# Two-layer modulated transformer trunk: attention, gated convolution and MLPs

A Trainium2 kernel in raw Bass, and a series of changes to it. Each change is traced through the code, then its result is given.

The kernel streams weight chunks from DRAM through `raw` buffers, splits each into a high and a low float32r part, and lets PE form three products per row into PSUM banks 0 to 3. The sync queue issues those loads, ACT and DVE make the splits, and DVE takes the finished groups at `W_TAIL` out of PSUM, scales them by the gate rows and adds them to `res`, followed by a layer norm. Modulation tiles are accumulated in `mod_acc` between weight chunks, and `sum_mod` runs on PE for each block listed in `SUMS_AFTER`, behind the chunk named there. Every hand-over between engines, and also between dependent DVE instructions, is a semaphore count such as `raw_used`, `chunk_mult`, `banks_free`, `half_mult` or `ln_stat`.

## The inputs

The reference program's inputs, by name, type and shape:

~~~text
x: float32 [1, 256, 2048]
c: float32 [1, 2048]
mod_w: float32 [2, 2048, 12288]
mod_b: float32 [2, 12288]
ln_g: float32 [2, 2, 2048]
ln_b: float32 [2, 2, 2048]
attn_w_qkv: float32 [1, 2048, 6144]
attn_w_o: float32 [1, 2048, 2048]
conv_w_in: float32 [1, 2048, 6144]
conv_w: float32 [1, 3, 2048]
conv_b: float32 [1, 2048]
conv_w_out: float32 [1, 2048, 2048]
mlp_w1: float32 [2, 2048, 8192]
mlp_b1: float32 [2, 8192]
mlp_w2: float32 [2, 8192, 2048]
mlp_b2: float32 [2, 2048]
~~~

## The kernel

This version passes the check below. Parts that the changes do not touch are left out, as marked.

~~~python
from contextlib import ExitStack
import numpy as np
import concourse.bass as bass
from concourse import mybir
F32 = mybir.dt.float32
F32R = mybir.dt.float32r
ALU = mybir.AluOpType
ACT = mybir.ActivationFunctionType
P = 128
CREDIT_RAW = 8
CREDIT_SPLIT = 4
CREDIT_BANKS = 2
CREDIT_STAGE = 2
SHIFT_M, SCALE_M, GATE_M, SHIFT_F, SCALE_F, GATE_F = range(6)
UNITS = 6
def build_trunk(nc, x, c, mod_w, mod_b, ln_g, ln_b, attn_w_qkv, attn_w_o,
                conv_w_in, conv_w, conv_b, conv_w_out, mlp_w1, mlp_b1, mlp_w2, mlp_b2, out):
    _, T, D = x.shape
    DEPTH = mod_w.shape[0]
    FF = mlp_w1.shape[2]
    KT = D // P
    TT = T // P
    HEADS = KT
    GC = 512
    GT = GC // P
    NCH = 8
    CK = KT // NCH
    NG = D // GC
    FC = FF // D
    SLOTS = 4
    SPARES = 2
    HELD = SLOTS + SPARES
    ALPHA = (2.0 * DEPTH) ** 0.25
    EPS = 1e-5
    ZSCALE = float(P) ** -0.5
    LNS = 2 * DEPTH
    assert DEPTH == 2 and T == 2 * P and KT == 16 and conv_w.shape[1] == 3
    W_O = 3 * NG
    W_MLP = [W_O + NG, 0]
    W_CIN = W_MLP[0] + 2 * NG * FC
    W_COUT = W_CIN + 3 * NG
    W_MLP[1] = W_COUT + NG
    W_END = W_MLP[1] + 2 * NG * FC
    W_TAIL = [W_O, W_CIN - NG, W_COUT, W_END - NG]
    N_CHUNKS = W_END * NCH
    S_CONV = NG * FC
    S_MLP = [0, S_CONV + 2 * NG]
    U_MLP = [0, NG * FC + 3 * NG]
    U_CIN = NG * FC
    UNIT_GROUPS = ([W_MLP[0] + f * 2 * NG + g for f in range(FC) for g in range(NG)]
                   + [W_CIN + i for i in range(3 * NG)]
                   + [W_MLP[1] + f * 2 * NG + g for f in range(FC) for g in range(NG)])
    QUADS = P // 32
    SWAP_DMAS = 16 * QUADS
    QUARTERS = KT // GT
    PART_CH = GT // CK
    QK, QKV = 2 * NG, 3 * NG
    LEADING = 6
    VISITS = ([(0, g, (0,)) for g in range(LEADING)] + [(0, g, (1,)) for g in range(LEADING)]
              + [(0, g, (0, 1)) for g in range(LEADING, QKV)]
              + [(r, g, (0, 1)) for r in range(1, QUARTERS) for g in range(QKV)])
    CHUNKS = [(v, jj) for v, (_, _, jjs) in enumerate(VISITS) for jj in jjs]
    LAST_CHUNK = {v: n for n, (v, _) in enumerate(CHUNKS)}
    N_VISITS = len(VISITS)
    QC = QKV * PART_CH
    BANK0 = N_VISITS - W_O
    def goes_on(v):
        return LEADING <= v < 2 * LEADING or QKV + LEADING <= v < N_VISITS
    MODT = UNITS * KT
    RING = 5
    WIDE = 2 * GC
    WT = WIDE // P
    HALVES = D // WIDE
    UNIT_ORDER = [GATE_M, SHIFT_F, SCALE_F, GATE_F, UNITS + SHIFT_M, UNITS + SCALE_M, UNITS + SHIFT_F,
                  UNITS + SCALE_F, UNITS + GATE_M, UNITS + GATE_F]
    GATES = [GATE_M, GATE_F, UNITS + GATE_M, UNITS + GATE_F]
    STARTS = QUARTERS + 1
    N_BLOCKS = STARTS + HALVES * len(UNIT_ORDER)
    PAIRS = KT // 2
    START_TILES = 2 * PAIRS
    PART_OPS = 2 * PAIRS + 1
    def start_tiles(b):
        return slice(b * GT // 2, (b + 1) * GT // 2) if b < 2 else slice((b - 1) * GT, b * GT)
    def unit_of(b):
        return UNIT_ORDER[(b - STARTS) // HALVES], (b - STARTS) % HALVES
    def block_of(unit, half=HALVES - 1):
        return STARTS + HALVES * UNIT_ORDER.index(unit) + half
    TURNED = STARTS + HALVES * UNIT_ORDER.index(GATE_F)
    def is_gate(b):
        return b >= STARTS and unit_of(b)[0] in GATES
    def previous_gate(b):
        return max(i for i in range(b) if is_gate(i))
    def gates_split(b):
        return sum(is_gate(i) for i in range(b + 1))
    def reduced(b):
        return sum(not is_gate(i) for i in range(2, b + 1))
    def gates_turned(b):
        return sum(is_gate(i) for i in range(TURNED, b + 1))
    def mods_written(b):
        return 2 * STARTS + sum(not is_gate(i) for i in range(STARTS, b + 1))
    def chained(i):
        if i < START_TILES:
            return i // PAIRS * PART_OPS + 2 * (i % PAIRS + 1)
        return 2 * PART_OPS + i - START_TILES + 1
    def tile_loaded(i):
        return 16 * sum(2 if s < START_TILES else 1 for s in range(i % RING, i + 1, RING))
    def block_chained(b):
        return PART_OPS * (b + 1) if b < 2 else chained(KT * b - 1)
    AHEAD = 4
    N_O, N_HEADS, N_MLP0 = W_O * NCH, W_O * NCH + SLOTS, W_MLP[0] * NCH
    FIRST_STEP = LEADING
    TILES_FIRST = START_TILES
    X_LOAD, X_TURN = 9, 14
    HEAD_TILES = {s: 1 for s in range(3, 16) if s != 13} | {16: 2, 17: 2, 18: 1}
    N_HEAD_TILES = sum(HEAD_TILES.values())
    SCORES_AT = {N_O - 10: 0, N_O - 7: 1, N_O - 2: 2}
    SOFT_AT = {N_O - 5: 0, N_O - 1: 1, N_O + SLOTS - 1: 2}
    SOFTPLUS_AT = {N_O - 3: 0, N_O - 1: 1, N_O + 2: 2}
    HEADS_BLOCK, HEADS_SUM, HEADS_WRITE = 8, 12, 13
    SUMS_AFTER = {18: 2, 38: 3, 52: 4, 69: 5, 82: 6, 92: 7, N_HEADS + 6: 9, N_HEADS + 21: 10}
    WRITE_AFTER = {20: 2, 42: 3, 56: 4, 73: 5, 86: 6, 96: 7, N_HEADS + 10: 9, N_HEADS + 27: 10}
    TWO_TILES = (10, 13, 16, 18, 30, 36, 42, 48, 54, 60, 66, 71, 76, 81, 86, 90)
    NO_TILES = (19, 20, 21, 22, 23)
    def start_tile(n):
        return PAIRS + (n - 1) * PAIRS // (LEADING - 1)
    def tiles_early(n):
        if n < N_O:
            return 0 if n <= FIRST_STEP or n in NO_TILES else 2 if n in TWO_TILES else 1
        return int(n < N_HEADS + 23)
    TURN_BEHIND = {5: (0,), 6: (1,), 7: (2, 3)}
    H_HIGH_ORDER = [(0, 0), (0, 1), (0, 2), (1, 0), (1, 1), (0, 3), (1, 2), (1, 3)]
    H_LOW_ORDER = [(0, 0), (0, 1), (1, 0), (0, 2), (1, 1), (0, 3), (1, 2), (1, 3)]
    def h_highs(n, t, q):
        return n * TT * NG + H_HIGH_ORDER.index((t, q)) + 1
    def h_lows(n, t, q):
        return n * TT * NG + H_LOW_ORDER.index((t, q)) + 1
    def room_for_tiles(n):
        w, j = divmod(n - SLOTS, NCH)
        if w == W_MLP[0] + 1 or w == W_CIN + 1 or w == W_MLP[1] + 1 or W_CIN + NG <= w < W_COUT and j not in (1, 3, 5):
            return 0
        return int(w not in UNIT_GROUPS or W_CIN <= w < W_COUT or j < NCH - 3)
# ... lines 142 to 153 left out
    TILES_OF = [tiles_early(n) for n in range(N_MLP0)]
    TURN_AT, PART_AT, FOLD_AT, MOD_AT, LINE_AT, ROW_AT = {}, {}, {}, {}, {}, {}
# ... lines 156 to 176 left out
    GATE_AT = {n: b for n, b in SUMS_AFTER.items() if is_gate(b)}
    TILE_AT = [TILES_FIRST]
# ... lines 179 to 181 left out
    V_C, V_MODB, V_LNG = 0, KT, KT + DEPTH * MODT
    V_LNB = V_LNG + LNS * KT
    V_CW = V_LNB + LNS * KT
    V_CB = V_CW + 3 * KT
    V_B1 = V_CB + KT
    V_ALL = V_B1 + DEPTH * FF // P
    ctx = ExitStack()
    with ctx:
        def sb(name, shape, dt=F32):
            return ctx.enter_context(nc.sbuf_tensor(name, shape, dt))
        def sem(name):
            return ctx.enter_context(nc.semaphore(name))
        with ExitStack() as early:
            q_t = early.enter_context(nc.sbuf_tensor("q_t", [P, KT, T], F32))
            k_t = early.enter_context(nc.sbuf_tensor("k_t", [P, KT, T], F32))
            v_tok = early.enter_context(nc.sbuf_tensor("v_tok", [P, TT, D], F32))
            early.enter_context(nc.sbuf_tensor("under_res", [P, TT, D], F32))
        with ExitStack() as early:
            early.enter_context(nc.sbuf_tensor("under_hid", [P, 2, KT, T], F32R))
            spare_high = early.enter_context(nc.sbuf_tensor("spare_high", [P, SPARES, CK, GC], F32R))
            spare_low = early.enter_context(nc.sbuf_tensor("spare_low", [P, SPARES, CK, GC], F32R))
# ... lines 203 to 215 left out
        with ExitStack() as before_tails:
            masked = before_tails.enter_context(nc.sbuf_tensor("masked", [P, P], F32R))
        gated = sb("gated", [P, GT, T + 2])
        ZC = T + P
# ... lines 220 to 222 left out
        with ExitStack() as before_mlp:
            gate_high = before_mlp.enter_context(nc.sbuf_tensor("gate_high", [P, WIDE], F32R))
        turned_parts = sb("turned_parts", [P, WIDE])
        with ExitStack() as before_heads:
            gate_low = before_heads.enter_context(nc.sbuf_tensor("gate_low", [P, WIDE], F32R))
# ... lines 228 to 247 left out
        BY_PE, BY_POOL = (0,), (1,)
        root_diag = stage[:, 0, 0, 0:P]
        bank = [ctx.enter_context(nc.psum_tensor(f"bank{i}", [P, 512], F32)) for i in range(8)]
# ... lines 251 to 255 left out
        def turned_sums(b):
            return bank[4], bank[1 if b == HEADS_BLOCK else 7]
        c_ps = bank[5][:, 0:KT]
        def start_ps(v):
            return bank[2 * (v % 2)], bank[2 * (v % 2) + 1]
        def x_in_ps(k):
            return bank[5 + k % GT // 2][:, T * (k % 2):T * (k % 2 + 1)]
        def h0_pieces(b):
            if b == 0:
                return [(slice(k, k + 1), stage[:, 0, k:k + 1]) for k in range(GT // 2)]
            return [(start_tiles(b), stage[:, 0, GT // 2:GT] if b == 1 else stage[:, (b - 1) % 2])]
        H0_PIECES = [sum(len(h0_pieces(i)) for i in range(b + 1)) for b in range(STARTS)]
        LEAD = 3
        STEPS = HEADS + 3
        MASK = 2.0 ** 100
        c_in = sem("c_in")
        c_turned = sem("c_turned")
        small_in = sem("small_in")
        x_in = sem("x_in")
        gate_in = sem("gate_in")
        rows_in = sem("rows_in")
        y_in = sem("y_in")
        consts = sem("consts")
        raw_in = [sem(f"raw_in{j}") for j in range(NCH)]
        mod_in = [sem(f"mod_in{r}") for r in range(RING)]
        raw_used = sem("raw_used")
        high_done = sem("high_done")
        chunk_mult = sem("chunk_mult")
        banks_free = sem("banks_free")
        parts_out = sem("parts_out")
        post_done = sem("post_done")
        half_mult = sem("half_mult")
        swapped = sem("swapped")
        y_copied = sem("y_copied")
        lifted = sem("lifted")
        pads = sem("pads")
        hidden_high = sem("hidden_high")
        squared = sem("squared")
        mod_chain = sem("mod_chain")
        gate_upper = sem("gate_upper")
        gate_split = sem("gate_split")
        mod_sums = sem("mod_sums")
        mod_reduced = sem("mod_reduced")
        mod_done = sem("mod_done")
        gate_done = sem("gate_done")
        biases_in = sem("biases_in")
        mod_turned = sem("mod_turned")
        parts_summed = sem("parts_summed")
# ... lines 304 to 349 left out
        def flat(t):
            return t.rearrange("p k t -> p (k t)")
# ... lines 352 to 354 left out
        END = W_END - NG + NG - 1
        LAST = [w + NG - 1 for w in W_TAIL[:LNS - 1]]
        FIRST = [w + NG for w in W_TAIL[:LNS - 1]]
        def slot_of(n):
            w, j = divmod(n, NCH)
            if w in LAST and j >= SLOTS:
                return j if j < HELD else j - HELD
            if w in FIRST and j < SLOTS:
                return j + SPARES
            return n % SLOTS
        def free_after(n):
# ... lines 366 to 372 left out
            return n - SLOTS
        def chunk_slots(n):
            if n // NCH == END and n % NCH < SLOTS:
                halves = [t[:, :, :].rearrange("p k t -> p (k t)").rearrange("p (s c n) -> p s c n", s=SLOTS, c=CK)
                          for t in (h_high, h_low)]
                return halves[0][:, n % SLOTS], halves[1][:, n % SLOTS]
            slot = slot_of(n)
            if slot >= SLOTS:
                return spare_high[:, slot - SLOTS], spare_low[:, slot - SLOTS]
            return w_high[:, slot], w_low[:, slot]
# ... lines 383 to 385 left out
        gate_lines = nc.dram_tensor("gate_lines", (HALVES * (len(GATES) - 1), WIDE), F32, kind="Internal").ap()
        scaled = flat(gated[:, :, :])[:, 0:TT * GC].rearrange("p (t n) -> p t n", t=TT)
        def by_quads(t):
            return flat(t).rearrange("p (n a s) -> p n a s", a=QUADS, s=32)
        feat = flat(stage[:, 1]).rearrange("p (a n s) -> p n a s", a=QUADS, s=32)
        def feat_of(m):
            return feat_quads[:, :, m * T // QUADS:(m + 1) * T // QUADS]
        def turned_h(q):
            return sig_rows[:, q * GC:(q + 1) * GC].rearrange("p (m t) -> p m t", m=GT)
        def cols(g):
            return slice(g * GC, (g + 1) * GC)
        def toks(t):
            return slice(t * P, (t + 1) * P)
        block = ctx.enter_context(nc.Block())
        @block.sync
        def _(sp_):
# ... lines 402 to 415 left out
            def load_chunk(n):
# ... lines 417 to 421 left out
                else:
                    rows, k0, col = weights(n // NCH)
                    k = k0 + CK * (n % NCH)
                    src = rows[:, k:k + CK, col:col + GC]
                sp_.wait_ge(raw_used, n + 1)
                sp_.dma_start(raw[:, n % NCH, :, :], src).then_inc(raw_in[n % NCH], 16)
            def load_tiles(i0, i1):
                for i in range(i0, i1):
# ... lines 430 to 438 left out
                    elif b < QUARTERS:
                        sp_.dma_start(mod_raw[:, i % RING, :].rearrange("p (a n) -> p a n", a=2),
                                      mod_units[:, k, 0:2, b * GC:(b + 1) * GC]).then_inc(mod_in[i % RING], 16)
                    else:
                        unit, half = unit_of(b + 1)
# ... lines 444 to 475 left out
            def fold_sums(b):
                i = b - TURNED
                sp_.wait_ge(parts_summed, i + 1)
                if i:
                    sp_.wait_ge(fold_used, i)
                for a in range(QUADS):
                    sp_.dma_start(folded[:, a, :], part_sums[32 * a:32 * (a + 1)]).then_inc(fold_in, 16)
            def write_line(b):
                i = gates_turned(b) - 1
                sp_.wait_ge(gate_formed, i + 1)
                sp_.dma_start(gate_lines[i].rearrange("(q m) -> q m", m=WT), gate_cols[:, :]).then_inc(line_out, 16)
            def load_row(b):
                i = gates_turned(b) - 1
                sp_.wait_ge(line_out, 16 * (i + 1))
                sp_.wait_ge(banks_free, BANK0 + CREDIT_BANKS + W_TAIL[i // HALVES] + NG)
                sp_.dma_start(gate_row[:, i % HALVES * WIDE:(i % HALVES + 1) * WIDE],
                              gate_lines[i].partition_broadcast(P)).then_inc(gate_rows, 16)
# ... lines 493 to 536 left out
            def step(ins):
                n_coef[0] += 1
                ins.then_inc(coefs, 1)
                pool.wait_ge(coefs, n_coef[0])
# ... lines 541 to 564 left out
        COEF_DONE = [4 * (n + 1) for n in range(LNS - 1)]
# ... lines 566 to 597 left out
            def load_rows(n, g_dst, b_dst):
                act.dma_start(g_dst, ln_g[n // 2, n % 2].partition_broadcast(P)).then_inc(rows_in, 16)
                act.dma_start(b_dst, ln_b[n // 2, n % 2].partition_broadcast(P)).then_inc(rows_in, 16)
            def load_y(layer, t):
                act.dma_start(y_tok[:, t, :], mlp_b2[layer].partition_broadcast(P)).then_inc(y_in, 16)
            def load_later(n, g):
                if n % 2 == 0 and g == 2:
                    load_y(n // 2, 0)
# ... lines 606 to 633 left out
            def visit_banks(v):
                r, g, _ = VISITS[v]
                if g >= QK:
                    rows = v_tok[:, :, cols(g - QK)]
                    return [(start_ps(v)[t][:, :], rows[:, t, :]) for t in range(TT)]
                rows = flat((q_t, k_t)[g // NG][:, g % NG * GT:(g % NG + 1) * GT, :])
                return [(start_ps(v)[b][:, :], rows[:, b * 2 * T:(b + 1) * 2 * T]) for b in range(2)]
            def take_out(v):
                act.wait_ge(chunk_mult, LAST_CHUNK[v] + 1 + CREDIT_SPLIT)
                r, g, _ = VISITS[v]
                for src, dst in visit_banks(v):
                    ins = act.activation(dst, src, ACT.Copy,
                                         scale=ZSCALE if r == QUARTERS - 1 and g < NG else 1.0)
                ins.then_inc(parts_out if goes_on(v + 2) else banks_free, 1)
            def put_back(v):
                act.wait_ge(parts_out, sum(goes_on(u) for u in range(2, v + 1)))
                for dst, src in visit_banks(v):
                    ins = act.activation(dst, src, ACT.Copy)
                ins.then_inc(banks_free, 1)
# ... lines 653 to 661 left out
            def attend(a):
                act.wait_ge(att_cum, a + 1)
                if a >= 3:
                    act.wait_ge(att_o, a - 2)
                act.activation(probs[:, a % 3, :], z_ps[a][:, 0:ZC], ACT.Exp).then_inc(att_a, 1)
# ... lines 667 to 686 left out
            def output_high(o):
                act.wait_ge(att_o, o + 1)
                act.activation(h_high[:, o, :], o_ps[o % 2], ACT.Copy).then_inc(att_hi, 1)
# ... lines 690 to 709 left out
            def make_h_high(n, t, q):
                act.wait_ge(x_free, (n * TT + t) * NG + q + 1)
                act.activation(h_high[:, q * GT:(q + 1) * GT, toks(t)], turned_h(q), ACT.Copy).then_inc(h_high_done, 1)
            def make_both(n, t, q):
                make_h(n, t, q)
                make_h_high(n, t, q)
            def root(n, t):
                i = n * TT + t
                var, r = roots[:, t, 0:1], roots[:, t, 1:2]
                act.wait_ge(ln_chain, 5 * i + 2)
                act.activation(r, var, ACT.Ln).then_inc(root_act, 1)
                act.wait_ge(root_act, 2 * i + 1)
                act.activation(r, r, ACT.Exp, scale=-0.5).then_inc(root_act, 1)
# ... lines 723 to 757 left out
            def hidden_group(layer, f, g, late):
                highs(f * (2 * NG) + g + W_MLP[layer], late, SLOTS if f or g else NCH, NCH - 1)
            def last_turned(layer, f):
                turned_hidden(layer, f, NG - 1)
                if f == 0:
                    load_y(layer, 1)
# ... lines 764 to 789 left out
            def turned_conv(i):
                act.wait_ge(swapped, SWAP_DMAS * (U_CIN + i + 1))
                act.activation(by_quads(y[:, i * GT:(i + 1) * GT, :]), feat, ACT.Copy).then_inc(y_copied, 1)
# ... lines 793 to 807 left out
        def _(dve):
# ... lines 809 to 846 left out
            def write_block(b):
# ... lines 848 to 853 left out
                if b < STARTS:
# ... lines 855 to 857 left out
                    for part, unit in ((0, SHIFT_M), (1, SCALE_M)):
                        t = unit * KT + ks.start
                        dve.tensor_tensor(mod[:, t:t + n], (sums if b > 1 else mod_ps)[:, n * part:n * (part + 1)],
                                          vec[:, V_MODB + t:V_MODB + t + n], ALU.add).then_inc(mod_done, 1)
                    dve.wait_ge(mod_done, 2 * (b + 1))
                    dve.tensor_scalar(coef0[:, ks], mod[:, t:t + n], 1.0, 1.0, ALU.add, ALU.mult
# ... lines 864 to 866 left out
                if is_gate(b):
                    dve.wait_ge(gate_in, 16 * (GATES.index(unit) + 1))
                    for i in range(2):
                        row = gate_row[:, half * WIDE + i * GC:half * WIDE + (i + 1) * GC]
                        dve.tensor_tensor(row, row, gate_ps[i][:, :], ALU.add).then_inc(gate_done, 1)
                    return
                t = unit * KT + half * WT
                dve.tensor_tensor(mod[:, t:t + WT], sums[:, 0:WT], vec[:, V_MODB + t:V_MODB + t + WT],
                                  ALU.add).then_inc(mod_done, 1)
            def turn_sums(b):
                cols_ = mod_acc[:, b % 2, :]
# ... lines 878 to 884 left out
            def sum_parts(b):
                dve.wait_ge(mod_turned, b - TURNED + 1)
                dve.tensor_reduce(part_sums[:, :], turned_parts[:, :].rearrange("p (n j) -> p n j", j=32),
                                  mybir.AxisListType.X, ALU.add).then_inc(parts_summed, 1)
            def finish_sums(b):
                i = b - TURNED
                unit, half = unit_of(b)
                dve.wait_ge(fold_in, 16 * QUADS * (i + 1))
                dve.tensor_reduce(sums[:, 0:WT], folded[:, :, :].rearrange("p a m -> p m a"),
                                  mybir.AxisListType.X, ALU.add).then_inc(fold_used, 1)
                dve.wait_ge(fold_used, i + 1)
                if is_gate(b):
# ... lines 897 to 899 left out
                    dve.tensor_tensor(gate_cols[:, :], sums[:, 0:WT], gate_bias[:, GATES.index(unit) - 1, half],
                                      ALU.add).then_inc(gate_formed, 1)
                    return
                t = unit * KT + half * WT
                dve.tensor_tensor(mod[:, t:t + WT], sums[:, 0:WT], vec[:, V_MODB + t:V_MODB + t + WT],
                                  ALU.add).then_inc(mod_done, 1)
            def gate_ready(n):
                if n:
                    dve.wait_ge(gate_rows, 16 * HALVES * n)
                else:
                    dve.wait_ge(gate_done, 2 * HALVES)
            def low_h0(b):
                pieces = h0_pieces(b)
                for i, (ks, rows) in enumerate(pieces):
                    dve.wait_ge(h0_high, H0_PIECES[b] - len(pieces) + i + 1)
                    dve.tensor_tensor(h_low[:, ks, :], rows, h_high[:, ks, :].bitcast(F32), ALU.subtract
                                      ).then_inc(h0_done, 1)
            def low(n):
                dve.wait_ge(high_done, n + 1)
                high, low_ = chunk_slots(n)
                dve.tensor_tensor(low_, raw[:, n % NCH], high.bitcast(F32), ALU.subtract).then_inc(raw_used, 1)
            def step(n):
                low(n)
# ... lines 923 to 959 left out
            def softplus(s):
                dve.wait_ge(att_l, s + 1)
                if s >= 3:
                    dve.wait_ge(att_cum, s - 2)
                dve.scalar_tensor_tensor(out=sp[s % 3], in0=z_ps[s][:, 0:ZC], scalar=0.0,
                                         in1=soft[s % 2], op0=ALU.max, op1=ALU.add).then_inc(att_sp, 1)
            for n in range(LEADING + 2, N_O + SLOTS):
                step(n)
# ... lines 968 to 970 left out
            for s in range(LEAD, STEPS + 1):
# ... lines 972 to 981 left out
                head_tile += HEAD_TILES.get(s, 0)
            def take(n, g, t):
                w = W_TAIL[n] + g
                if g == NG - 1 and t == 0:
                    dve.wait_ge(half_mult, n + 1)
                else:
                    dve.wait_ge(chunk_mult, w * NCH + CREDIT_SPLIT + NCH)
                gate_ready(n)
                ins = dve.scalar_tensor_tensor(out=scaled[:, t, :], in0=gate_row[:, cols(g)], scalar=1.0,
                                               in1=bank[2 * (g % 2) + t][:, :], op0=ALU.add, op1=ALU.mult)
                if t == 0:
                    ins.then_inc(ln_tmp, 1)
                    dve.wait_ge(ln_tmp, n * NG + g + 1)
                else:
                    ins.then_inc(banks_free, 1)
                    dve.wait_ge(banks_free, BANK0 + CREDIT_BANKS + w + 1)
                rows = res[:, t, cols(g)]
                if n % 2 == 0:
                    ins = dve.scalar_tensor_tensor(out=rows, in0=rows, scalar=ALPHA, in1=scaled[:, t, :],
                                                   op0=ALU.mult, op1=ALU.add)
                else:
                    ins = dve.tensor_tensor(rows, rows, scaled[:, t, :], ALU.add)
                ins.then_inc(ln_res, 1)
                dve.wait_ge(ln_res, (n * NG + g) * TT + t + 1)
                dve.bn_stats(stats[:, t, g, :], rows).then_inc(ln_stat, 1)
            def take_both(n, g):
                for t in range(TT):
                    take(n, g, t)
            def variance(n, t):
                first = 5 * (n * TT + t)
                dve.wait_ge(ln_stat, (n + 1) * NG * TT - (TT - 1 - t))
                dve.bn_aggr(moments[:, t, :], stats[:, t].rearrange("p g s -> p (g s)")).then_inc(ln_chain, 1)
                dve.wait_ge(ln_chain, first + 1)
                dve.tensor_scalar(roots[:, t, 0:1], moments[:, t, 1:2], EPS, 1.0, ALU.add, ALU.mult
                                  ).then_inc(ln_chain, 1)
                dve.wait_ge(ln_chain, first + 2)
            def newton(n, t):
                first = 5 * (n * TT + t)
                var, r, a = (roots[:, t, i:i + 1] for i in range(3))
                dve.wait_ge(root_act, 2 * (n * TT + t + 1))
                dve.scalar_tensor_tensor(out=a, in0=r, scalar=r, in1=var, op0=ALU.mult, op1=ALU.mult
                                         ).then_inc(ln_chain, 1)
                dve.wait_ge(ln_chain, first + 3)
                dve.tensor_scalar(a, a, -0.5, 1.5, ALU.mult, ALU.add).then_inc(ln_chain, 1)
                dve.wait_ge(ln_chain, first + 4)
                dve.tensor_tensor(r, r, a, ALU.mult).then_inc(ln_chain, 1)
                dve.wait_ge(ln_chain, first + 5)
            def normalise(n, t, q):
                dve.tensor_scalar(res[:, t, cols(q)], res[:, t, cols(q)], moments[:, t, 0:1], roots[:, t, 1:2],
                                  ALU.subtract, ALU.mult).then_inc(xn_done, 1)
            def low_h(n, t, q):
                dve.wait_ge(h_high_done, h_highs(n, t, q))
                hs = slice(q * GT, (q + 1) * GT)
                dve.tensor_tensor(h_low[:, hs, toks(t)], turned_h(q), h_high[:, hs, toks(t)].bitcast(F32),
                                  ALU.subtract).then_inc(h_done, 1)
# ... lines 1037 to 1086 left out
            def turn_quads(u):
                w = UNIT_GROUPS[u]
                if u:
                    dve.wait_ge(swapped, SWAP_DMAS * u)
                dve.wait_ge(chunk_mult, w * NCH + CREDIT_SPLIT + NCH)
                for t in range(TT):
                    ins = dve.transpose(turned_quads.rearrange("p c (m t s) -> p t m c s", m=GT, t=TT)[:, t],
                                        bank[2 * (u % 2) + t][:, :].rearrange("p (m s c) -> p m c s", m=GT, c=QUADS))
                ins.then_inc(banks_free, 1)
            def turned_hidden(layer, f, g):
                dve.wait_ge(hidden_high, f * NG + g + layer * NG * FC + 1)
                high = hid_high[:, g * GT:(g + 1) * GT, :].bitcast(F32)
                dve.tensor_tensor(by_quads(hid_low[:, g * GT:(g + 1) * GT, :]), feat, by_quads(high), ALU.subtract
                                  ).then_inc(post_done, 1)
# ... lines 1101 to 1120 left out
            def down_group(layer, f, g):
                w = f * (2 * NG) + g + W_MLP[layer] + NG
                steps(w, None, None if g else lambda: turned_hidden(layer, f, NG - 1), SLOTS + 2)
                dve.wait_ge(y_in, 16 * TT * (layer + 1))
                dve.wait_ge(chunk_mult, w * NCH + CREDIT_SPLIT + NCH)
                for t in range(TT):
                    yt = y_tok[:, t, cols(g)]
# ... lines 1128 to 1138 left out
            def turned_conv(i):
# ... lines 1140 to 1145 left out
                if i >= 2 * NG:
                    hg = hid_high[:, g * GT:(g + 1) * GT, :]
                    dve.tensor_tensor(feat, feat, by_quads(y[:, g * GT:(g + 1) * GT, :]), ALU.mult).then_inc(conv_c, 1)
                    dve.wait_ge(conv_c, g * 2 + 1)
                    dve.tensor_copy(by_quads(hg), feat).then_inc(conv_c, 1)
# ... lines 1151 to 1164 left out
                for tap in (2, 1, 0):
                    for m in range(GT):
# ... lines 1167 to 1171 left out
                        if tap == 2:
                            dve.tensor_scalar(yt, src, vec[:, at:at + 1], vec[:, cb:cb + 1], ALU.mult,
                                              ALU.add).then_inc(conv_step, 1)
                        else:
                            ins = dve.scalar_tensor_tensor(out=yt, in0=src, scalar=vec[:, at:at + 1], in1=yt,
                                                           op0=ALU.mult, op1=ALU.add)
                            if tap == 1:
                                ins.then_inc(conv_step, 1)
                ins.then_inc(post_done, 1)
            for i in range(3 * NG):
                steps(W_CIN + i, None, (lambda: turned_conv(i - 1)) if i else None, SLOTS + 2,
                      (lambda k: residual(1, k)) if i == 1 else None, SLOTS if i else NCH)
                turn_quads(U_CIN + i)
            tail(2, lambda: turned_conv(3 * NG - 1))
            mlp(1)
            n = LNS - 1
            dve.wait_ge(rows_in, 32 * LNS)
            for t in range(TT):
                if t:
                    take(n, NG - 1, t)
                variance(n, t)
                mean, r = moments[:, t, 0:1], roots[:, t, 1:2]
                for q in range(NG):
                    rows = res[:, t, cols(q)]
                    dve.scalar_tensor_tensor(out=rows, in0=rows, scalar=mean, in1=g_last[:, cols(q)],
                                             op0=ALU.subtract, op1=ALU.mult).then_inc(out_mean, 1)
                    if q == 0:
                        newton(n, t)
                    if t == TT - 1 and q in BY_PE + BY_POOL:
                        continue
                    dve.wait_ge(out_mean, t * NG + q + 1)
                    dve.scalar_tensor_tensor(out=rows, in0=rows, scalar=r, in1=b_last[:, cols(q)],
                                             op0=ALU.mult, op1=ALU.add).then_inc(out_done, 1)
        @block.tensor
        def _(pe):
            pe.nop().then_inc(chunk_mult, CREDIT_SPLIT)
            pe.wait_ge(consts, 5)
            pe.wait_ge(c_in, 16)
# ... lines 1210 to 1213 left out
            for b, n in enumerate(rows):
                dst = bank[7 if b < 3 else 6]
                pe.transpose(dst[:, at[b]:at[b] + n], vrow[0:n, b, :], ident[0:n, 0:n]).then_inc(turned, 1)
            def turn_x(q):
                pe.wait_ge(x_in, 32 if q else 16)
# ... lines 1219 to 1227 left out
            turn_x(0)
            def feature_row(dsts, k, wh, wl, first, last):
                for m in range(GT):
                    c = slice(m * P, (m + 1) * P)
# ... lines 1232 to 1237 left out
                return ins
            def token_row(par, t, k, wh, wl, high, low, first, last):
                dst, c = bank[2 * par + t][:, :], slice(t * P, (t + 1) * P)
                pe.matmul(dst, high[:, k, c], wh, start=first, stop=False, skip_group_check=True)
                pe.matmul(dst, high[:, k, c], wl, start=False, stop=False, skip_group_check=True)
                return pe.matmul(dst, low[:, k, c], wh, start=False, stop=last, skip_group_check=True)
            def token_high(par, t, k, wh, wl, high):
                dst, c = bank[2 * par + t][:, :], slice(t * P, (t + 1) * P)
                pe.matmul(dst, high[:, k, c], wh, start=False, stop=False, skip_group_check=True)
                pe.matmul(dst, high[:, k, c], wl, start=False, stop=False, skip_group_check=True)
            def token_low(par, t, k, wh, low):
                return pe.matmul(bank[2 * par + t][:, :], low[:, k, t * P:(t + 1) * P], wh, start=False,
                                 stop=k == KT - 1, skip_group_check=True)
# ... lines 1251 to 1269 left out
            def sum_after(n):
                if n in SUMS_AFTER:
                    sum_mod(SUMS_AFTER[n])
            pe.wait_ge(consts, 8)
            def scores(s):
# ... lines 1275 to 1283 left out
                pe.matmul(z[:, 0:ZC].rearrange("p (b q) -> p b q", b=3)[:, 0:3:2, :], masked[:],
                          neg_tri[:].unsqueeze(1).broadcast_to([P, 2, P]), start=False, stop=True,
                          skip_group_check=True).then_inc(att_z, 1)
            def sums(a):
                z, m = z_ps[a], sp[a % 3]
                pe.wait_ge(att_sp, a + 1)
                pe.matmul(z[:, 0:T], neg_tri[:].bitcast(F32), m[:, 0:T], start=False, stop=False, skip_group_check=True)
                pe.matmul(z[:, P:T], neg_ones[:], m[:, T:ZC], start=False, stop=False, skip_group_check=True)
                pe.matmul(z[:, T:ZC], neg_tri[:].bitcast(F32), m[:, T:ZC], start=False, stop=True,
                          skip_group_check=True).then_inc(att_cum, 1)
            def output(o):
                dst = o_ps[o % 2]
# ... lines 1296 to 1302 left out
                pe.matmul(dst[:, P:T], v_tok[:, 1, o * P:(o + 1) * P], probs[:, o % 3, T:ZC],
                          start=False, stop=True, skip_group_check=True).then_inc(att_o, 1)
            sum_mod(0)
            for n, (v, jj) in enumerate(CHUNKS):
                r, g, jjs = VISITS[v]
                if jj == jjs[0]:
                    pe.wait_ge(banks_free, v + 1)
                pe.wait_ge(raw_used, CREDIT_RAW + n + 1)
                wh, wl = w_high[:, n % SLOTS], w_low[:, n % SLOTS]
                for kk in range(CK):
                    k = CK * jj + kk
                    pe.wait_ge(h0_done, k + 1 if r == 0 and jj == 0 else H0_PIECES[r + 1])
                    begins, ends = r == 0 and k == 0, k == GT - 1
                    if g < QK:
                        ins = feature_row(start_ps(v), r * GT + k, wh[:, kk, :], wl[:, kk, :], begins, ends)
                    else:
                        for t in range(TT):
                            ins = token_row(v % 2, t, r * GT + k, wh[:, kk, :], wl[:, kk, :], h_high, h_low,
                                            begins, ends)
                ins.then_inc(chunk_mult, 1)
                if n == LEADING - 2:
                    sum_mod(1)
                sum_after(n)
                if n % QC == X_TURN and n // QC + 1 < QUARTERS:
                    turn_x(n // QC + 1)
                if n in SCORES_AT:
                    if SCORES_AT[n] == LEAD - 1:
                        sums(0)
                        pe.wait_ge(mod_reduced, 2 * reduced(HEADS_BLOCK - 1))
                    scores(SCORES_AT[n])
            pe.wait_ge(banks_free, BANK0 + CREDIT_BANKS + W_O - 1)
            def chunk(w, par, j, tiles, high, low):
                pe.wait_ge(raw_used, w * NCH + CREDIT_RAW + j + 1)
                wh, wl = chunk_slots(w * NCH + j)
                for kk in range(CK):
                    for t in tiles:
                        k = CK * j + kk
                        ins = token_row(par, t, k, wh[:, kk, :], wl[:, kk, :], high, low, k == 0, k == KT - 1)
                return ins
            def group(w, par, high, low, ready=None, ready_high=None):
                pe.wait_ge(banks_free, w + BANK0 + 1)
                whole = NCH - PART_CH if ready_high else NCH
                for j in range(whole):
                    if ready:
                        ready(j)
                    chunk(w, par, j, range(TT), high, low).then_inc(chunk_mult, 1)
                    sum_after(w * NCH + j)
                for j in range(whole, NCH):
                    ready_high(j)
                    pe.wait_ge(raw_used, w * NCH + CREDIT_RAW + j + 1)
                    wh, wl = chunk_slots(w * NCH + j)
                    for kk in range(CK):
                        for t in range(TT):
                            token_high(par, t, CK * j + kk, wh[:, kk, :], wl[:, kk, :], high)
                for j in range(whole, NCH):
                    ready(j)
                    wh, wl = chunk_slots(w * NCH + j)
                    for kk in range(CK):
                        for t in range(TT):
                            ins = token_low(par, t, CK * j + kk, wh[:, kk, :], low)
                    ins.then_inc(chunk_mult, 1)
                    sum_after(w * NCH + j)
            def last_group(n, par, high, low, ready=None):
                w = W_TAIL[n] + NG - 1
                pe.wait_ge(banks_free, w + BANK0 + 1)
                alone = 0 if w == END else NCH - HELD
                for j in range(alone):
                    if ready:
                        ready(j)
                    chunk(w, par, j, range(TT), high, low).then_inc(chunk_mult, 1)
                    sum_after(w * NCH + j)
                for j in range(alone, NCH):
                    if ready:
                        ready(j)
                    ins = chunk(w, par, j, (0,), high, low)
                ins.then_inc(half_mult, 1)
                for j in range(alone, NCH):
                    chunk(w, par, j, (1,), high, low).then_inc(chunk_mult, 1)
                    if n < LNS - 1:
                        turn_xn(n, 0, TURN_BEHIND.get(j, ()))
            def turn_xn(n, t, parts):
                for q in parts:
                    i = (n * TT + t) * NG + q
                    pe.wait_ge(xn_done, i + 1)
                    if i >= NG:
                        pe.wait_ge(x_free, i - NG + 1)
                    for m in range(GT):
                        at = (q * GT + m) * P
                        ins = pe.transpose(x_ps[i % NG][:, m * P:(m + 1) * P], res[:, t, at:at + P], ident[:])
                    ins.then_inc(xn_turned, 1)
            def first_group(n):
                w = W_TAIL[n] + NG
                pe.wait_ge(banks_free, w + BANK0 + 1)
                for t in range(TT):
                    for j in range(SLOTS):
                        pe.wait_ge(h_done, h_lows(n, t, j * CK // GT))
                        ins = chunk(w, 0, j, (t,), h_high, h_low)
                        if t:
                            ins.then_inc(chunk_mult, 1)
                        elif j == SLOTS - 2:
                            turn_xn(n, 1, range(NG))
                for j in range(SLOTS, NCH):
                    pe.wait_ge(h_done, h_lows(n, 1, j * CK // GT))
                    chunk(w, 0, j, range(TT), h_high, h_low).then_inc(chunk_mult, 1)
                    sum_after(w * NCH + j)
            def heads(s):
                if s < HEADS:
                    scores(s)
                if s < HEADS + 2:
                    sums(s - 2)
                output(s - 3)
# ... lines 1414 to 1417 left out
            def o_ready(j):
                pe.wait_ge(att_lo, CK * (j + 1))
            def o_ready_first(j):
                if j in (1, 2):
                    heads(STEPS - 3 + j)
                o_ready(j)
            def tail(n, high, low, ready, first_ready, ready_high=None):
                w0 = W_TAIL[n]
                for g in range(NG - 1):
                    group(w0 + g, g % 2, high, low, ready if g else first_ready, None if g else ready_high)
                last_group(n, (NG - 1) % 2, high, low, ready)
                if n < LNS - 1:
                    first_group(n)
            def mlp(layer):
                w0, s0 = W_MLP[layer], S_MLP[layer]
                for f in range(FC):
# ... lines 1434 to 1437 left out
                    def ready(j):
                        pe.wait_ge(post_done, sf + CREDIT_STAGE + CK * j // GT + 1)
                    def ready_high(j):
                        pe.wait_ge(hidden_high, (layer * FC + f) * NG + CK * j // GT + 1)
                    if f < FC - 1:
                        for g in range(NG):
# ... lines 1444 to 1449 left out
            def conv_ready(j):
                pe.wait_ge(post_done, CREDIT_STAGE + S_CONV + NG + CK * j // GT + 1)
            def conv_ready_high(j):
                pe.wait_ge(conv_c, 2 * (CK * j // GT + 1))
            tail(2, hid_high, hid_low, conv_ready, conv_ready, conv_ready_high)
            mlp(1)
            pe.wait_ge(rows_in, 32 * LNS)
            for q in BY_PE:
                pe.matmul(bank[4 + q][:, :], ident[:], b_last[:, cols(q)], start=True, stop=False)
# ... lines 1459 to 1463 left out
_INS = ["x", "c", "mod_w", "mod_b", "ln_g", "ln_b", "attn_w_qkv", "attn_w_o", "conv_w_in", "conv_w",
        "conv_b", "conv_w_out", "mlp_w1", "mlp_b1", "mlp_w2", "mlp_b2"]
def kernel(**inputs):
# ... lines 1467 to 1470 left out
    for name in _INS:
        a = np.ascontiguousarray(inputs[name])
        arrays[f"in_{name}"] = a
        args.append(nc.dram_tensor(f"in_{name}", a.shape, mybir.dt.from_np(a.dtype), kind="ExternalInput").ap())
    shape = inputs["x"].shape
    out = nc.dram_tensor("out", shape, F32, kind="ExternalOutput").ap()
# ... lines 1477 to 1480 left out
~~~

## The check

Each version is built for the chip and then run in the instruction-level simulator with its race detector on. The run must end, and the outputs must be finite and agree with the reference within bounds. A version can fail by a data race (a PSUM bank conflict among them), a semaphore race, a deadlock, NaN or inf, wrong values, a read of memory that it has not written, or a refusal by the build. The simulator fills memory that was never written with NaN and refuses most reads of bytes that still belong to an earlier tile.

## Change 1, to the kernel above

~~~diff
--- before.py
+++ after.py
@@ -117,8 +117,8 @@
     SOFT_AT = {N_O - 5: 0, N_O - 1: 1, N_O + SLOTS - 1: 2}
     SOFTPLUS_AT = {N_O - 3: 0, N_O - 1: 1, N_O + 2: 2}
     HEADS_BLOCK, HEADS_SUM, HEADS_WRITE = 8, 12, 13
-    SUMS_AFTER = {18: 2, 38: 3, 52: 4, 69: 5, 82: 6, 92: 7, N_HEADS + 6: 9, N_HEADS + 21: 10}
-    WRITE_AFTER = {20: 2, 42: 3, 56: 4, 73: 5, 86: 6, 96: 7, N_HEADS + 10: 9, N_HEADS + 27: 10}
+    SUMS_AFTER = {18: 2, 38: 3, 52: 4, 69: 5, 82: 6, 92: 7, N_HEADS + 3: 9, N_HEADS + 20: 10}
+    WRITE_AFTER = {20: 2, 42: 3, 56: 4, 73: 5, 86: 6, 96: 7, N_HEADS + 7: 9, N_HEADS + 26: 10}
     TWO_TILES = (10, 13, 16, 18, 30, 36, 42, 48, 54, 60, 66, 71, 76, 81, 86, 90)
     NO_TILES = (19, 20, 21, 22, 23)
     def start_tile(n):
~~~

The change moves the `SUMS_AFTER` entries of blocks 9 and 10 three chunks and one chunk earlier, and their `WRITE_AFTER` entries by the same amounts. Two things are to be checked: whether every tile of blocks 9 and 10 can be counted in `mod_chain` without waiting on a chunk behind the moved `sum_mod`, and whether the PSUM banks from `turned_sums` have no pending access at the new points.

`TILES_FIRST`, `tiles_early` and `HEAD_TILES` schedule 16 tiles, then 100 in steps 7 to 95, 4 in steps 96 to 99 and 17 in the head loop: 137 before step `N_HEADS` = 100. One per step follows, so block 9's last tile, the 144th, falls in step 106 and block 10's, the 160th, in step 122. By `slot_of`, chunks 106 and 122 reuse the slots of chunks 102 and 118, which PE has multiplied before it stops behind chunks 103 and 120. The writes, at 107 and 126, follow those steps. Chunk 120 is `j` = 0 of the last group, inside `range(alone)`, so `sum_after` is still called.

`turned_sums` gives both blocks `bank[4]` and `bank[7]`. Chunk 103 is `j` = 7, behind `o_ready(7)`, which waits for `att_lo` of 16, one per head. Block 8 is written at head step 13, before step 106; block 9 at 107, before step 122. `turn_xn` waits on `xn_done`, whose statistics need `half_mult` and hence chunk 127, behind the write at 126. Both places hold.

Verdict: it passes the check.

Result: the version passed the check.

## Change 2, to the kernel above

~~~diff
--- before.py
+++ after.py
@@ -56,6 +56,7 @@
     PART_CH = GT // CK
     QK, QKV = 2 * NG, 3 * NG
     LEADING = 6
+    SPLIT_CH = 2
     VISITS = ([(0, g, (0,)) for g in range(LEADING)] + [(0, g, (1,)) for g in range(LEADING)]
               + [(0, g, (0, 1)) for g in range(LEADING, QKV)]
               + [(r, g, (0, 1)) for r in range(1, QUARTERS) for g in range(QKV)])
@@ -285,6 +286,9 @@
         parts_out = sem("parts_out")
         post_done = sem("post_done")
         half_mult = sem("half_mult")
+        last_half = sem("last_half")
+        last_tmp = sem("last_tmp")
+        last_res = sem("last_res")
         swapped = sem("swapped")
         y_copied = sem("y_copied")
         lifted = sem("lifted")
@@ -1004,13 +1008,37 @@
                 ins.then_inc(ln_res, 1)
                 dve.wait_ge(ln_res, (n * NG + g) * TT + t + 1)
                 dve.bn_stats(stats[:, t, g, :], rows).then_inc(ln_stat, 1)
+            def take_half(half):
+                n, g, t = LNS - 1, NG - 1, TT - 1
+                c = slice(g * GC + half * GC // 2, g * GC + (half + 1) * GC // 2)
+                part = slice(half * GC // 2, (half + 1) * GC // 2)
+                if half:
+                    dve.wait_ge(chunk_mult, (W_TAIL[n] + g) * NCH + CREDIT_SPLIT + NCH)
+                else:
+                    dve.wait_ge(last_half, 1)
+                    gate_ready(n)
+                dve.scalar_tensor_tensor(out=scaled[:, t, part], in0=gate_row[:, c], scalar=1.0,
+                                         in1=bank[2 * (g % 2) + t][:, part], op0=ALU.add, op1=ALU.mult
+                                         ).then_inc(last_tmp, 1)
+                dve.wait_ge(last_tmp, half + 1)
+                rows = res[:, t, c]
+                dve.tensor_tensor(rows, rows, scaled[:, t, part], ALU.add).then_inc(last_res, 1)
+                dve.wait_ge(last_res, half + 1)
+                if half:
+                    dve.bn_stats(stats[:, t - 1, NG - 1, :], rows).then_inc(ln_stat, 1)
+                else:
+                    dve.bn_stats(stats[:, t, g, :], rows).then_inc(last_tmp, 1)
             def take_both(n, g):
                 for t in range(TT):
                     take(n, g, t)
             def variance(n, t):
                 first = 5 * (n * TT + t)
                 dve.wait_ge(ln_stat, (n + 1) * NG * TT - (TT - 1 - t))
-                dve.bn_aggr(moments[:, t, :], stats[:, t].rearrange("p g s -> p (g s)")).then_inc(ln_chain, 1)
+                pieces = stats[:, :, :, :].rearrange("p t g s -> p (t g s)")[:, t * NG * 6:(t + 1) * NG * 6]
+                if n == LNS - 1 and t == TT - 1:
+                    pieces = stats[:, :, :, :].rearrange("p t g s -> p (t g s)")[:, (t * NG - 1) * 6:(t + 1) * NG * 6]
+                    dve.wait_ge(last_tmp, 3)
+                dve.bn_aggr(moments[:, t, :], pieces).then_inc(ln_chain, 1)
                 dve.wait_ge(ln_chain, first + 1)
                 dve.tensor_scalar(roots[:, t, 0:1], moments[:, t, 1:2], EPS, 1.0, ALU.add, ALU.mult
                                   ).then_inc(ln_chain, 1)
@@ -1188,7 +1216,8 @@
             dve.wait_ge(rows_in, 32 * LNS)
             for t in range(TT):
                 if t:
-                    take(n, NG - 1, t)
+                    take_half(0)
+                    take_half(1)
                 variance(n, t)
                 mean, r = moments[:, t, 0:1], roots[:, t, 1:2]
                 for q in range(NG):
@@ -1339,6 +1368,18 @@
                         k = CK * j + kk
                         ins = token_row(par, t, k, wh[:, kk, :], wl[:, kk, :], high, low, k == 0, k == KT - 1)
                 return ins
+            def chunk_half(w, par, j, half, high, low):
+                pe.wait_ge(raw_used, w * NCH + CREDIT_RAW + j + 1)
+                wh, wl = chunk_slots(w * NCH + j)
+                t, c = TT - 1, slice(half * GC // 2, (half + 1) * GC // 2)
+                dst, toks_ = bank[2 * par + t][:, c], slice(t * P, (t + 1) * P)
+                for kk in range(CK):
+                    k = CK * j + kk
+                    pe.matmul(dst, high[:, k, toks_], wh[:, kk, c], start=False, stop=False, skip_group_check=True)
+                    pe.matmul(dst, high[:, k, toks_], wl[:, kk, c], start=False, stop=False, skip_group_check=True)
+                    ins = pe.matmul(dst, low[:, k, toks_], wh[:, kk, c], start=False, stop=k == KT - 1,
+                                    skip_group_check=True)
+                return ins
             def group(w, par, high, low, ready=None, ready_high=None):
                 pe.wait_ge(banks_free, w + BANK0 + 1)
                 whole = NCH - PART_CH if ready_high else NCH
@@ -1376,10 +1417,20 @@
                         ready(j)
                     ins = chunk(w, par, j, (0,), high, low)
                 ins.then_inc(half_mult, 1)
+                if w == END:
+                    for j in range(NCH - SPLIT_CH):
+                        chunk(w, par, j, (1,), high, low).then_inc(chunk_mult, 1)
+                    for half in range(2):
+                        for j in range(NCH - SPLIT_CH, NCH):
+                            ins = chunk_half(w, par, j, half, high, low)
+                            if half:
+                                ins.then_inc(chunk_mult, 1)
+                        if not half:
+                            ins.then_inc(last_half, 1)
+                    return
                 for j in range(alone, NCH):
                     chunk(w, par, j, (1,), high, low).then_inc(chunk_mult, 1)
-                    if n < LNS - 1:
-                        turn_xn(n, 0, TURN_BEHIND.get(j, ()))
+                    turn_xn(n, 0, TURN_BEHIND.get(j, ()))
             def turn_xn(n, t, parts):
                 for q in parts:
                     i = (n * TT + t) * NG + q
~~~

The change splits the final group's second token tile into two column halves for its last two chunks, and `take_half` handles each half separately. Two things are to be checked: whether PE's writes to the upper columns of `bank[3]` stay apart from the DVE read of its lower columns, and whether each `last_tmp` wait in `take_half` covers the `scaled` write just before it.

For the last group `w` equals `END` and `par` is 1, so token tile 1 accumulates in `bank[3]` on all 128 partitions. PE runs six whole chunks, then the two split chunks on columns 0 to 255, and the last of those matmuls increments `last_half`. PE goes straight on with `half` = 1: two chunks, `CK` = 2 rows and three matmuls each, twelve writes to columns 256 to 511. Its `raw_used` waits were already met in the first half.

`take_half(0)` waits for `last_half` and the gate row, then reads `bank[3]`, columns 0 to 255. DVE's wait that covers the twelve writes, on `chunk_mult`, stands only in `take_half(1)`. The Trainium skill's PSUM page makes two engines collide by bank and 32-partition quadrant, disjoint columns included, so the read races with PE.

`last_tmp` reaches 1 at the first `scaled` write and 2 at the first `bn_stats`. The second half waits for 2, which leaves out its own write, the third. That fault lies later in DVE's queue, so the bank is met first.

Verdict: it fails with a data race.

Result: the version failed with a data race.

~~~text
PsumBankConflict: PSUM bank conflict (core 0): DVE READ(bank3) and the earlier PE WRITE(bank3) both use PSUM bank 3, partitions 0-31, and nothing orders them: the earlier instruction is PE instruction #10330 and engine DVE is only synchronized with PE instructions through #10318. Two engines may not access one 2048-byte PSUM bank within the same 32-partition quadrant at the same time, reads included and whether or not their bytes overlap (here partitions 0-127 on PE and 0-127 on DVE): the bank is one single-ported RAM per partition and the hardware does not arbitrate. On trn2 the NEFF runs to completion and NRT reports TRAINIUM_NC_ERROR_TYPE_PSUM_COLLISION (NRT_EXEC_COMPLETED_WITH_ERR, code 1004), a colliding read can return corrupted data and a colliding Activation or DVE write is mostly dropped; measured for every pairing of a PE write, an Activation read or write and a DVE read or write in one block, clean across quadrants and across banks. Order the two with a semaphore wait, or put them on different banks. (neuron-cc's scheduler fences such pairs, in a pass concourse does not run; Tile serializes the accesses to each PSUM bank.)
[cut]
~~~

## Change 3, to the kernel above

~~~diff
--- before.py
+++ after.py
@@ -56,6 +56,7 @@
     PART_CH = GT // CK
     QK, QKV = 2 * NG, 3 * NG
     LEADING = 6
+    SPLIT_CH = 3
     VISITS = ([(0, g, (0,)) for g in range(LEADING)] + [(0, g, (1,)) for g in range(LEADING)]
               + [(0, g, (0, 1)) for g in range(LEADING, QKV)]
               + [(r, g, (0, 1)) for r in range(1, QUARTERS) for g in range(QKV)])
@@ -285,6 +286,9 @@
         parts_out = sem("parts_out")
         post_done = sem("post_done")
         half_mult = sem("half_mult")
+        last_half = sem("last_half")
+        last_tmp = sem("last_tmp")
+        last_res = sem("last_res")
         swapped = sem("swapped")
         y_copied = sem("y_copied")
         lifted = sem("lifted")
@@ -1004,13 +1008,37 @@
                 ins.then_inc(ln_res, 1)
                 dve.wait_ge(ln_res, (n * NG + g) * TT + t + 1)
                 dve.bn_stats(stats[:, t, g, :], rows).then_inc(ln_stat, 1)
+            def take_half(half):
+                n, g, t = LNS - 1, NG - 1, TT - 1
+                c = slice(g * GC + half * GC // 2, g * GC + (half + 1) * GC // 2)
+                part = slice(half * GC // 2, (half + 1) * GC // 2)
+                if half:
+                    dve.wait_ge(chunk_mult, (W_TAIL[n] + g) * NCH + CREDIT_SPLIT + NCH)
+                else:
+                    dve.wait_ge(last_half, 1)
+                    gate_ready(n)
+                dve.scalar_tensor_tensor(out=scaled[:, t, part], in0=gate_row[:, c], scalar=1.0,
+                                         in1=bank[2 * (g % 2) + t][:, part], op0=ALU.add, op1=ALU.mult
+                                         ).then_inc(last_tmp, 1)
+                dve.wait_ge(last_tmp, half + 1)
+                rows = res[:, t, c]
+                dve.tensor_tensor(rows, rows, scaled[:, t, part], ALU.add).then_inc(last_res, 1)
+                dve.wait_ge(last_res, half + 1)
+                if half:
+                    dve.bn_stats(stats[:, t - 1, NG - 1, :], rows).then_inc(ln_stat, 1)
+                else:
+                    dve.bn_stats(stats[:, t, g, :], rows).then_inc(last_tmp, 1)
             def take_both(n, g):
                 for t in range(TT):
                     take(n, g, t)
             def variance(n, t):
                 first = 5 * (n * TT + t)
                 dve.wait_ge(ln_stat, (n + 1) * NG * TT - (TT - 1 - t))
-                dve.bn_aggr(moments[:, t, :], stats[:, t].rearrange("p g s -> p (g s)")).then_inc(ln_chain, 1)
+                pieces = stats[:, :, :, :].rearrange("p t g s -> p (t g s)")[:, t * NG * 6:(t + 1) * NG * 6]
+                if n == LNS - 1 and t == TT - 1:
+                    pieces = stats[:, :, :, :].rearrange("p t g s -> p (t g s)")[:, (t * NG - 1) * 6:(t + 1) * NG * 6]
+                    dve.wait_ge(last_tmp, 3)
+                dve.bn_aggr(moments[:, t, :], pieces).then_inc(ln_chain, 1)
                 dve.wait_ge(ln_chain, first + 1)
                 dve.tensor_scalar(roots[:, t, 0:1], moments[:, t, 1:2], EPS, 1.0, ALU.add, ALU.mult
                                   ).then_inc(ln_chain, 1)
@@ -1188,7 +1216,8 @@
             dve.wait_ge(rows_in, 32 * LNS)
             for t in range(TT):
                 if t:
-                    take(n, NG - 1, t)
+                    take_half(0)
+                    take_half(1)
                 variance(n, t)
                 mean, r = moments[:, t, 0:1], roots[:, t, 1:2]
                 for q in range(NG):
@@ -1339,6 +1368,18 @@
                         k = CK * j + kk
                         ins = token_row(par, t, k, wh[:, kk, :], wl[:, kk, :], high, low, k == 0, k == KT - 1)
                 return ins
+            def chunk_half(w, par, j, half, high, low):
+                pe.wait_ge(raw_used, w * NCH + CREDIT_RAW + j + 1)
+                wh, wl = chunk_slots(w * NCH + j)
+                t, c = TT - 1, slice(half * GC // 2, (half + 1) * GC // 2)
+                dst, toks_ = bank[2 * par + t][:, c], slice(t * P, (t + 1) * P)
+                for kk in range(CK):
+                    k = CK * j + kk
+                    pe.matmul(dst, high[:, k, toks_], wh[:, kk, c], start=False, stop=False, skip_group_check=True)
+                    pe.matmul(dst, high[:, k, toks_], wl[:, kk, c], start=False, stop=False, skip_group_check=True)
+                    ins = pe.matmul(dst, low[:, k, toks_], wh[:, kk, c], start=False, stop=k == KT - 1,
+                                    skip_group_check=True)
+                return ins
             def group(w, par, high, low, ready=None, ready_high=None):
                 pe.wait_ge(banks_free, w + BANK0 + 1)
                 whole = NCH - PART_CH if ready_high else NCH
@@ -1376,10 +1417,20 @@
                         ready(j)
                     ins = chunk(w, par, j, (0,), high, low)
                 ins.then_inc(half_mult, 1)
+                if w == END:
+                    for j in range(NCH - SPLIT_CH):
+                        chunk(w, par, j, (1,), high, low).then_inc(chunk_mult, 1)
+                    for half in range(2):
+                        for j in range(NCH - SPLIT_CH, NCH):
+                            ins = chunk_half(w, par, j, half, high, low)
+                            if half:
+                                ins.then_inc(chunk_mult, 1)
+                        if not half:
+                            ins.then_inc(last_half, 1)
+                    return
                 for j in range(alone, NCH):
                     chunk(w, par, j, (1,), high, low).then_inc(chunk_mult, 1)
-                    if n < LNS - 1:
-                        turn_xn(n, 0, TURN_BEHIND.get(j, ()))
+                    turn_xn(n, 0, TURN_BEHIND.get(j, ()))
             def turn_xn(n, t, parts):
                 for q in parts:
                     i = (n * TT + t) * NG + q
~~~

The change computes the last three chunks of the final group's second token tile in two column halves, each finished by its own `take_half` call. Two things are to be checked: whether each `last_tmp` wait in `take_half` covers the `scaled` write it precedes the read of, and whether the lower-half read of `bank[3]` is kept apart from PE's upper-half matmuls.

`last_tmp` is incremented three times: by the `scaled` write of half 0, by the `bn_stats` of half 0, and by the `scaled` write of half 1. `take_half(0)` waits for 1, which is its own write. `take_half(1)` waits for 2, a count the `bn_stats` already supplies, so its `tensor_tensor` is not held for the third. That is a fault, but it stands behind the whole of `take_half(0)` in DVE's queue.

In that first call `scalar_tensor_tensor` reads `bank[2 * (g % 2) + t]`, with `g` = 3 and `t` = 1: `bank[3]`, columns 0 to 255. It is held by `last_half` and the gate row. PE increments `last_half` on the last matmul of half 0 and then, with no wait on DVE's read, issues three chunks of `CK` = 2 rows and three matmuls: eighteen writes to columns 256 to 511 of `bank[3]`. The wait on `chunk_mult` that covers them comes only in `take_half(1)`. Both engines use all 128 partitions, and the Trainium skill's PSUM page counts a collision per bank and quadrant whatever the columns. The read and the writes are unordered, and this is met first.

Verdict: it fails with a data race.

Result: the version failed with a data race.

~~~text
PsumBankConflict: PSUM bank conflict (core 0): DVE READ(bank3) and the earlier PE WRITE(bank3) both use PSUM bank 3, partitions 0-31, and nothing orders them: the earlier instruction is PE instruction #10336 and engine DVE is only synchronized with PE instructions through #10318. Two engines may not access one 2048-byte PSUM bank within the same 32-partition quadrant at the same time, reads included and whether or not their bytes overlap (here partitions 0-127 on PE and 0-127 on DVE): the bank is one single-ported RAM per partition and the hardware does not arbitrate. On trn2 the NEFF runs to completion and NRT reports TRAINIUM_NC_ERROR_TYPE_PSUM_COLLISION (NRT_EXEC_COMPLETED_WITH_ERR, code 1004), a colliding read can return corrupted data and a colliding Activation or DVE write is mostly dropped; measured for every pairing of a PE write, an Activation read or write and a DVE read or write in one block, clean across quadrants and across banks. Order the two with a semaphore wait, or put them on different banks. (neuron-cc's scheduler fences such pairs, in a pass concourse does not run; Tile serializes the accesses to each PSUM bank.)
[cut]
~~~

## Change 4, to the kernel above

~~~diff
--- before.py
+++ after.py
@@ -56,6 +56,7 @@
     PART_CH = GT // CK
     QK, QKV = 2 * NG, 3 * NG
     LEADING = 6
+    SPLIT_CH = 2
     VISITS = ([(0, g, (0,)) for g in range(LEADING)] + [(0, g, (1,)) for g in range(LEADING)]
               + [(0, g, (0, 1)) for g in range(LEADING, QKV)]
               + [(r, g, (0, 1)) for r in range(1, QUARTERS) for g in range(QKV)])
@@ -285,6 +286,9 @@
         parts_out = sem("parts_out")
         post_done = sem("post_done")
         half_mult = sem("half_mult")
+        last_half = sem("last_half")
+        last_tmp = sem("last_tmp")
+        last_res = sem("last_res")
         swapped = sem("swapped")
         y_copied = sem("y_copied")
         lifted = sem("lifted")
@@ -1004,13 +1008,37 @@
                 ins.then_inc(ln_res, 1)
                 dve.wait_ge(ln_res, (n * NG + g) * TT + t + 1)
                 dve.bn_stats(stats[:, t, g, :], rows).then_inc(ln_stat, 1)
+            def take_half(half):
+                n, g, t = LNS - 1, NG - 1, TT - 1
+                c = slice(g * GC + half * GC // 2, g * GC + (half + 1) * GC // 2)
+                part = slice(half * GC // 2, (half + 1) * GC // 2)
+                if half:
+                    dve.wait_ge(chunk_mult, (W_TAIL[n] + g) * NCH + CREDIT_SPLIT + NCH)
+                else:
+                    dve.wait_ge(last_half, 1)
+                    gate_ready(n)
+                dve.scalar_tensor_tensor(out=scaled[:, t, part], in0=gate_row[:, c], scalar=1.0,
+                                         in1=bank[2 * (g % 2) + t][:, part], op0=ALU.add, op1=ALU.mult
+                                         ).then_inc(last_tmp, 1)
+                dve.wait_ge(last_tmp, half + 1)
+                rows = res[:, t, c]
+                dve.tensor_tensor(rows, rows, scaled[:, t, part], ALU.add).then_inc(last_res, 1)
+                dve.wait_ge(last_res, half + 1)
+                if half:
+                    dve.bn_stats(stats[:, t - 1, NG - 1, :], rows).then_inc(ln_stat, 1)
+                else:
+                    dve.bn_stats(stats[:, t, g, :], rows).then_inc(last_tmp, 1)
             def take_both(n, g):
                 for t in range(TT):
                     take(n, g, t)
             def variance(n, t):
                 first = 5 * (n * TT + t)
                 dve.wait_ge(ln_stat, (n + 1) * NG * TT - (TT - 1 - t))
-                dve.bn_aggr(moments[:, t, :], stats[:, t].rearrange("p g s -> p (g s)")).then_inc(ln_chain, 1)
+                pieces = stats[:, :, :, :].rearrange("p t g s -> p (t g s)")[:, t * NG * 6:(t + 1) * NG * 6]
+                if n == LNS - 1 and t == TT - 1:
+                    pieces = stats[:, :, :, :].rearrange("p t g s -> p (t g s)")[:, (t * NG - 1) * 6:(t + 1) * NG * 6]
+                    dve.wait_ge(last_tmp, 3)
+                dve.bn_aggr(moments[:, t, :], pieces).then_inc(ln_chain, 1)
                 dve.wait_ge(ln_chain, first + 1)
                 dve.tensor_scalar(roots[:, t, 0:1], moments[:, t, 1:2], EPS, 1.0, ALU.add, ALU.mult
                                   ).then_inc(ln_chain, 1)
@@ -1188,7 +1216,8 @@
             dve.wait_ge(rows_in, 32 * LNS)
             for t in range(TT):
                 if t:
-                    take(n, NG - 1, t)
+                    take_half(0)
+                    take_half(1)
                 variance(n, t)
                 mean, r = moments[:, t, 0:1], roots[:, t, 1:2]
                 for q in range(NG):
@@ -1339,6 +1368,20 @@
                         k = CK * j + kk
                         ins = token_row(par, t, k, wh[:, kk, :], wl[:, kk, :], high, low, k == 0, k == KT - 1)
                 return ins
+            def chunk_half(w, par, j, half, high, low):
+                pe.wait_ge(raw_used, w * NCH + CREDIT_RAW + j + 1)
+                wh, wl = chunk_slots(w * NCH + j)
+                t, c = TT - 1, slice(half * GC // 2, (half + 1) * GC // 2)
+                dst = bank[5][:, 0:GC // 2] if half else bank[2 * par + t][:, c]
+                toks_ = slice(t * P, (t + 1) * P)
+                for kk in range(CK):
+                    k = CK * j + kk
+                    pe.matmul(dst, high[:, k, toks_], wh[:, kk, c], start=half == 1 and k == KT - CK * SPLIT_CH,
+                              stop=False, skip_group_check=True)
+                    pe.matmul(dst, high[:, k, toks_], wl[:, kk, c], start=False, stop=False, skip_group_check=True)
+                    ins = pe.matmul(dst, low[:, k, toks_], wh[:, kk, c], start=False, stop=k == KT - 1,
+                                    skip_group_check=True)
+                return ins
             def group(w, par, high, low, ready=None, ready_high=None):
                 pe.wait_ge(banks_free, w + BANK0 + 1)
                 whole = NCH - PART_CH if ready_high else NCH
@@ -1376,10 +1419,20 @@
                         ready(j)
                     ins = chunk(w, par, j, (0,), high, low)
                 ins.then_inc(half_mult, 1)
+                if w == END:
+                    for j in range(NCH - SPLIT_CH):
+                        chunk(w, par, j, (1,), high, low).then_inc(chunk_mult, 1)
+                    for half in range(2):
+                        for j in range(NCH - SPLIT_CH, NCH):
+                            ins = chunk_half(w, par, j, half, high, low)
+                            if half:
+                                ins.then_inc(chunk_mult, 1)
+                        if not half:
+                            ins.then_inc(last_half, 1)
+                    return
                 for j in range(alone, NCH):
                     chunk(w, par, j, (1,), high, low).then_inc(chunk_mult, 1)
-                    if n < LNS - 1:
-                        turn_xn(n, 0, TURN_BEHIND.get(j, ()))
+                    turn_xn(n, 0, TURN_BEHIND.get(j, ()))
             def turn_xn(n, t, parts):
                 for q in parts:
                     i = (n * TT + t) * NG + q
~~~

The change splits the last two chunks of the final group's second token tile into column halves, with the upper half's matmuls directed to `bank[5]`. Two things are to be checked: whether `take_half(1)` consumes the upper columns' sum over all `KT` rows, from every bank holding part of it, and whether its `last_tmp` wait covers its own write of `scaled`.

`chunk_half` sends half 1 to `bank[5][:, 0:GC // 2]`, with `start` true at `k` = `KT - CK * SPLIT_CH` = 12. Rows 0 to 11 of the upper columns come from six whole chunks and stay in `bank[3]`; rows 12 to 15 are only in `bank[5]`. `take_half(1)` reads `bank[2 * (g % 2) + t][:, part]`, which is `bank[3]`, and `bank[5]` is never added. The upper columns therefore lose four of sixteen rows, a fault that shows only when the outputs are compared.

`last_tmp` gets its first count from half 0's `scaled` write and its second from half 0's `bn_stats(stats[:, t, g, :], rows).then_inc(last_tmp, 1)`. In `take_half(1)` the `scaled` write to columns 256 to 511 is the third, yet the line after it waits for `half + 1` = 2. That count stands before the write has completed, so `tensor_tensor` reads `scaled[:, t, part]` with nothing ordering it. The Trainium skill's VectorE page says that program order and the drain do not protect such a read. This race arises while the kernel still runs, so it is met before the wrong sums.

Verdict: it fails with a data race.

Result: the version failed with a data race.

~~~text
RaceCondition: Single-core race (core 0)
READ(gated) without proper synchronization with prior op WRITE(gated) which is DVE instruction #1794, but this READ is only synchronized with DVE instructions through #1793.
Prior Instruction I-10283 : DVE TensorScalarPtr wait:S[chunk_mult]>=772 out=[dt.float32@gated_set+768:[[1032, 128], [1, 256]]] in=[dt.float32@gate_row_set+1792:[[2048, 128], [1, 256]], 1, dt.float32@bank3_set+256:[[512, 128], [1, 256]]] op0=AluOpType.add reverse0=False op1=AluOpType.mult reverse1=False apply_transpose=False is_tensor_scalar_addr=False is_scalar_tensor_tensor=True is_tensor_tensor_scan=False negate_second_output=False  update:S[last_tmp]++1
[cut]
~~~
